# A change to a kernel

A Trainium2 kernel in raw Bass. Each change is traced through the code before it is run; then its result is given, and at the end why.

## The inputs

From the reference program:

~~~python
D_MODEL = 2048
BATCH = 1
SEQ = 256
DEPTH = 2
CHUNK = 64
Q_BLOCK = 128
D_DIFF = D_MODEL // 2
DIFF_HEAD_DIM = 128
DIFF_QK_HALF = DIFF_HEAD_DIM // 2
N_DIFF_HEADS = D_DIFF // DIFF_HEAD_DIM
DIFF_SCALE = 1.0 / math.sqrt(DIFF_QK_HALF)
D_POOL = D_MODEL // 4
POOL_WINDOWS = (2, 4, 8, 16)
N_POOL_GROUPS = len(POOL_WINDOWS)
POOL_GROUP = D_POOL // N_POOL_GROUPS
CONV_CH = D_MODEL // 4
CONV_K = 31
D_IN = 3 * D_DIFF + D_POOL + 2 * CONV_CH
D_MIX = D_DIFF + D_POOL + CONV_CH
D_FF = ((8 * D_MODEL // 3 + 127) // 128) * 128
FFN_CONV_K = 3
RMS_EPS = 1e-6
LN_EPS = 1e-5
kernel_name = "hybrid_diffattn_pool_conformer_convffn"
_drawn_inputs = setup_inputs
def setup_inputs(seed: int = 0) -> dict:
    key = jax.random.key(seed)
    ks = jax.random.split(key, 24)
    f32 = jnp.float32
    nrm = lambda k, shape, scale: jax.random.normal(k, shape, f32) * scale
    L = DEPTH
    return {
        "x": jax.random.normal(ks[0], (BATCH, SEQ, D_MODEL), f32),
        "norm_mix": 1.0 + nrm(ks[1], (L, D_MODEL), 0.05),
        "w_in": nrm(ks[2], (L, D_MODEL, D_IN), D_MODEL ** -0.5),
        "lam_q1": nrm(ks[3], (L, DIFF_QK_HALF), 0.1),
        "lam_k1": nrm(ks[4], (L, DIFF_QK_HALF), 0.1),
        "lam_q2": nrm(ks[5], (L, DIFF_QK_HALF), 0.1),
        "lam_k2": nrm(ks[6], (L, DIFF_QK_HALF), 0.1),
        "diff_head_gain": 1.0 + nrm(ks[7], (L, N_DIFF_HEADS, DIFF_HEAD_DIM), 0.05),
        "pool_w": nrm(ks[8], (L, N_POOL_GROUPS, POOL_GROUP, POOL_GROUP), POOL_GROUP ** -0.5),
        "pool_scale": 1.0 + nrm(ks[9], (L, D_POOL), 0.1),
        "conv_dw_w": nrm(ks[10], (L, CONV_K, CONV_CH), CONV_K ** -0.5),
        "conv_dw_b": nrm(ks[11], (L, CONV_CH), 0.02),
        "conv_ln_g": 1.0 + nrm(ks[12], (L, CONV_CH), 0.05),
        "conv_ln_b": nrm(ks[13], (L, CONV_CH), 0.02),
        "conv_pw_w": nrm(ks[14], (L, CONV_CH, CONV_CH), CONV_CH ** -0.5),
        "conv_pw_b": nrm(ks[15], (L, CONV_CH), 0.02),
        "w_out": nrm(ks[16], (L, D_MIX, D_MODEL), D_MIX ** -0.5),
        "norm_ffn": 1.0 + nrm(ks[17], (L, D_MODEL), 0.05),
        "w_ffn_in": nrm(ks[18], (L, D_MODEL, 2 * D_FF), D_MODEL ** -0.5),
        "ffn_conv_w": nrm(ks[19], (L, FFN_CONV_K, D_FF), FFN_CONV_K ** -0.5),
        "ffn_conv_b": nrm(ks[20], (L, D_FF), 0.02),
        "w_ffn_out": nrm(ks[21], (L, D_FF, D_MODEL), D_FF ** -0.5),
        "final_norm": 1.0 + nrm(ks[22], (D_MODEL,), 0.05),
    }
def setup_inputs(seed=0):
    import zlib
    import numpy as np
    out = dict(_drawn_inputs(seed))
    spreads = {}
    factors = {'conv_dw_b': 3.396, 'conv_ln_b': 7.193, 'conv_pw_b': 4.502, 'ffn_conv_b': 4.652}
    for name, (base, spread) in spreads.items():
        noise = np.random.default_rng([zlib.crc32(name.encode()), seed]).standard_normal(out[name].shape)
        drawn = base * np.exp(spread * noise) if base else spread * noise
        out[name] = __import__('jax').numpy.asarray(drawn.astype(out[name].dtype))
    for name, factor in factors.items():
        out[name] = (out[name] * factor).astype(out[name].dtype)
    return out
~~~

## The kernel

This version passes the check below. Parts that the changes do not touch are left out, as marked.

~~~python
import math
LAYERS = 2
DM = 2048
S = 256
P = 128
KC = DM // P
NH = 8
HALF = 64
CHUNK = 64
FF = 5504
FC = FF // P
POOL_WINDOWS = (2, 4, 8, 16)
CONV_K = 31
PAD = CONV_K - 1
NT = 4
RING = 4
# ... lines 17 to 19 left out
CV, CG, V0, Q0, K0, Q1, K1, V1, PO = range(9)
A_TILES = (4, 4, 2, 4, 4, 4, 4, 2, 4)
A_BANKS = ((0, 1, 2, 3), (5, 6, 7, 0), (4, 5), (1, 2, 3, 0), (4, 5, 6, 7), (1, 2, 3, 0), (1, 2, 3, 0), (2, 3), (0, 1, 2, 3))
# ... lines 23 to 33 left out
TA = [sum(A_TILES[:g]) for g in range(9)]
# ... lines 35 to 37 left out
TD = TT + 2 * NT
TILES = TD + 16
CREDIT = 8
DONE0, SLOT0 = 1, 1
LO0 = 1
P_NF, P_NN, P_HG, P_PS, P_DW = 0, 16, 32, 40, 44
# ... lines 44 to 46 left out
P_LI = P_FF + 4 * FC
NPAR = P_LI + 2
P_LAM = NPAR
K_ND, K_ID, K_ON, K_IC = 0, 256, 384, 512
NCON = K_IC + 4 * 16
# ... lines 52 to 58 stand in the diff
WARM = 9
# ... lines 60 to 66 stand in the diff
    for j in range(CJ):
        ends += [(C0 + 16 * j + 7, TC + 8 * j + 3), (C0 + 16 * j + 15, TC + 8 * j + 7)]
# ... lines 69 to 72 left out
SLOT_INCS = PIECES - len(ENDS)
def slot_count(idx):
# ... lines 75 to 81 stand in the diff
    from concourse import mybir
    from contextlib import ExitStack
    f32, f32r = mybir.dt.float32, mybir.dt.float32r
    ALU, ACT, AX = mybir.AluOpType, mybir.ActivationFunctionType, mybir.AxisListType
    ctx = ExitStack()
    with ctx:
        def sb(name, shape, dt=f32, where=ctx):
            return where.enter_context(nc.sbuf_tensor(name, shape, dt))
# ... lines 90 to 95 stand in the diff
        gains = sb("gains", [P, DM])
# ... lines 97 to 102 stand in the diff
        con = sb("con", [P, NCON])
        par = sb("par", [P, NPAR + 1])
        credit = sb("credit", [P, 2])
# ... lines 106 to 117 stand in the diff
            kT = sb("kT", [P, NH, S], f32, mixers)
            v = sb("v", [P, 2, NH * P], f32, mixers)
            glu = sb("glu", [P, NT, PAD + S], f32, mixers)
# ... lines 121 to 144 stand in the diff
        lam_in, lam_prod = lam_all[:, 0:256], lam_all[:, 256:384]
        quarter_of = [y[:], gt[:, :, 0:S], qT[:, 0:4, :], kT[:, 0:4, :]]
        dist, ident, ones = con[:, K_ND:K_ND + S], con[:, K_ID:K_ID + P], con[:, K_ON:K_ON + P]
# ... lines 148 to 151 left out
        acc_done = sem("acc_done")
        evacuated = sem("evacuated")
# ... lines 154 to 165 left out
        zeros_ready = sem("zeros_ready")
        lam_loaded = sem("lam_loaded")
# ... lines 168 to 174 stand in the diff
        glu_ready = sem("glu_ready")
# ... lines 176 to 182 stand in the diff
        lnstd_ready = sem("lnstd_ready")
        normed = sem("normed")
        swish_ready = sem("swish_ready")
        pw_done = sem("pw_done")
        chi_ready = sem("chi_ready")
        mixc_ready = sem("mixc_ready")
        qkv_ready = sem("qkv_ready")
# ... lines 190 to 202 stand in the diff
        head_rms = sem("head_rms")
        head_scaled = sem("head_scaled")
# ... lines 205 to 233 left out
        class Steps:
# ... lines 235 to 238 left out
            def step(self, ins):
                ins.then_inc(self.sem, 1)
                self.n += 1
            def settle(self, back=0):
                self.eng.wait_ge(self.sem, self.base + self.n - back)
        block = ctx.enter_context(nc.Block())
        @block.sync
        def _(sp):
# ... lines 247 to 254 stand in the diff
                             .rearrange("o p c -> p (o c)")).then_inc(raw_landed[s], 16)
            with sp.Fori(1, LAYERS * PIECES // RING) as r:
# ... lines 257 to 260 left out
            for t in range(2):
                sp.wait_ge(front_scaled[t], 1)
                sp.dma_start(outT[:, t, 0:FRONT], xt[:, t, 0:FRONT]).then_inc(stored[t], 16)
            for t in range(2):
                sp.wait_ge(back_scaled, t + 1)
                sp.dma_start(outT[:, t, FRONT:DM], xt[:, t, FRONT:DM]).then_inc(stored[2 + t], 16)
            for q in range(4):
                sp.wait_ge(stored[q], 16)
        @block.scalar
        def _(act):
            def gain_hi(c, gains):
                nc.scalar.activation(xg[:, c, 0:S], x[:, c, :], ACT.Copy,
# ... lines 273 to 284 stand in the diff
            act.wait_ge(half_landed, 16)
            high_half(0, 0, PIECE // 2, half_hi)
# ... lines 287 to 291 left out
            act.wait_ge(x_loaded[1], 16)
# ... lines 293 to 295 left out
            for l in range(LAYERS):
# ... lines 297 to 314 left out
                def halves(tile, banks, scales=(1.0,) * NT):
                    for i, b in enumerate(banks):
                        act.wait_ge(acc_done, l * TILES + tile + i + 1 + DONE0)
                        nc.scalar.activation(half[:, i, :], ps[b][:, S:2 * S], ACT.Copy,
                                             scale=scales[i]).then_inc(half_ready, 1)
# ... lines 320 to 331 left out
                def rms(n):
                    act.wait_ge(stat_done, l * 2 + n + 1)
                    w = S + 2 if n == 0 else S
                    nc.scalar.activation(rstd[:, 0:w], ps[4][:, 0:w], ACT.Sqrt, bias=eps[:, 0:1],
                                         scale=1.0 / DM).then_inc(rms_ready, 1)
# ... lines 337 to 341 left out
                def at(idx, fn, *args):
                    hooks.setdefault(idx, []).append((fn, args))
# ... lines 344 to 348 left out
                def load_params():
                    act.wait_ge(evacuated, l * TILES + CREDIT)
# ... lines 351 to 355 left out
                def load_pointwise():
                    act.dma_start(pw_sb[:], pww[bass.ds(l, 1)].rearrange("o p c n -> p (o c) n")) \
# ... lines 358 to 361 left out
                def lam_exps():
                    act.wait_ge(params_loaded, (l + 1) * 16)
                    act.wait_ge(lam_dots, l + 1)
                    nc.scalar.activation(sm[:, 0, 0:2], mx[:, 0, 0:2], ACT.Exp).then_inc(lam_exp, 1)
# ... lines 366 to 374 stand in the diff
                def ln_std():
                    act.wait_ge(lnsq_done, l + 1)
                    nc.scalar.activation(y[:, 0, :], MISC, ACT.Sqrt, bias=eps[:, 1:2],
                                         scale=1.0 / (4 * P)).then_inc(lnstd_ready, 1)
                def swish():
                    act.wait_ge(normed, l + 1)
                    for i in range(4):
# ... lines 382 to 389 stand in the diff
                    for b in range(2):
                        for m in range(2):
# ... lines 392 to 404 stand in the diff
                        act.wait_ge(head_done, l * NH + h)
                    nc.scalar.activation(attT[:], AT[:, 0:3 * P], ACT.Copy).then_inc(attT_ready, 1)
                def evac_v(g):
                    act.wait_ge(rstd_ready, l * 2 + 1)
                    hd = 0 if g == V0 else 4 * P
                    for t in range(2):
                        act.wait_ge(acc_done, l * TILES + TA[g] + t + 1 + DONE0)
                        nc.scalar.activation(v[:, t, hd:hd + 4 * P], ps[A_BANKS[g][t]][:], ACT.Copy,
                                             scale=rstd[:, S + t:S + t + 1]).then_inc(evacuated, 1)
                def first_taps():
                    act.wait_ge(params_loaded, (l + 1) * 16)
                    act.wait_ge(glu_ready, l + 1)
                    for i in range(NT):
# ... lines 418 to 437 stand in the diff
                    nc.scalar.activation(hr[:, 4 * q:4 * q + 4, :], hs[:, 4 * q:4 * q + 4, :], ACT.Sqrt,
                                         bias=eps[:, 0:1], scale=1.0 / P).then_inc(head_rms, 1)
                def head_hi(h, region):
                    act.wait_ge(headT_done, l * NH + h + 1)
                    nc.scalar.activation(mix[:, h, 0:S], region, ACT.Copy,
                                         scale=par[:, P_HG + h:P_HG + h + 1]).then_inc(hhi_ready, 1)
                def pool_hi(*tiles):
                    for i in tiles:
                        act.wait_ge(pool_done, l * 4 + i + 1)
                        nc.scalar.activation(mix[:, 8 + i, 0:S], POOLED[i], ACT.Copy,
                                             scale=par[:, P_PS + i:P_PS + i + 1]).then_inc(phi_ready, 1)
                def copy_turned(u):
                    g, t = divmod(u, 2)
                    act.wait_ge(x_turned, u + 1)
                    nc.scalar.activation(xt[:, t, g * COLS:g * COLS + COLS], ps[6 + t][:], ACT.Copy).then_inc(x_copied, 1)
# ... lines 453 to 466 left out
                def gate_taps(j, nt):
                    act.wait_ge(gate_ready, l * FFG + j + 1)
                    for i in range(nt):
                        col = P_FF + (j * NT + i) * 4
                        nc.scalar.activation(y[:, i, :], gt[:, i, 2:S + 2], ACT.Identity,
                                             bias=par[:, bass.ds(col + 3, 1)],
                                             scale=par[:, bass.ds(col + 2, 1)]).then_inc(tap_ready, 1)
                def gate_silu(j, nt):
                    act.wait_ge(taps_done, l * FC + j * NT + nt)
                    nc.scalar.activation(y[:, 0:nt, :], y[:, 0:nt, :], ACT.Silu).then_inc(silu_ready, 1)
                def up_halves(j, tile, nt):
                    act.wait_ge(evacuated, l * TILES + tile + CREDIT)
                    halves(tile, [4 + i for i in range(nt)])
                def hidden_hi(j, nt):
                    act.wait_ge(hid_ready, l * FFG + j + 1)
                    nc.scalar.activation(hidden[:, bass.ds(j * NT, nt), 0:S], half[:, 0:nt, :],
                                         ACT.Copy).then_inc(hidhi_ready, 1)
                for idx, load in ((6, load_params), (7, load_lam), (10, load_pointwise), (12, load_poolw)):
                    at(idx, load)
                for q, (idx, late) in enumerate(((5, B0 + 11), (6, B0 + 19), (7, B0 + 27), (7, C0 + 3))):
                    at(idx, square_quarter, 0, q)
                    at(late, square_quarter, 1, q)
# ... lines 489 to 516 stand in the diff
                    if g not in (V0, V1):
# ... lines 518 to 531 left out
                else:
# ... lines 533 to 535 left out
                    for g in range(3):
# ... lines 537 to 555 stand in the diff
                run(5, C0 + 21)
                with act.Fori(1, CJ) as j:
                    own = {}
                    pair_hooks(lambda k, *f: own.setdefault(k, []).append(f), j, 0, j * 8 + TC, 8, NT)
                    for rel in range(5, 21):
                        old = C0 + rel - RING
                        count = (("tile", l * TILES + j * 8 + ENDS[old] + 1 + DONE0) if old in ENDS else
# ... lines 563 to 572 left out
            nc.scalar.activation(rt[:], rt[:], ACT.Sqrt, bias=eps[:, 0:1], scale=1.0 / DM).then_inc(token_rms, 1)
# ... lines 574 to 576 left out
        def _(dve):
            st = Steps(dve, dve_step)
            step, settle = st.step, st.settle
# ... lines 580 to 602 left out
            for l in range(LAYERS):
# ... lines 604 to 609 left out
                def add_halves(tile, banks, dst, h0, scales=None):
                    for i, b in enumerate(banks):
                        dve.wait_ge(half_ready, l * HALVES + h0 + i + 1)
                        if scales:
                            ins = nc.vector.scalar_tensor_tensor(out=dst[i], in0=ps[b][:, 0:S], scalar=scales[i],
                                                                 in1=half[:, i, :], op0=ALU.mult, op1=ALU.add)
                        else:
                            ins = nc.vector.tensor_tensor(dst[i], ps[b][:, 0:S], half[:, i, :], ALU.add)
# ... lines 618 to 637 left out
                def fold_quarters(n):
# ... lines 639 to 641 left out
                    nc.vector.tensor_tensor(ssq[:], y[:, 0, :], y[:, 1, :], ALU.add).then_inc(ssq_ready, 1)
                def make_glu():
                    dve.wait_ge(gated, l + 1)
                    settle()
                    nc.vector.tensor_tensor(glu[:, :, PAD:], glu[:, :, PAD:], half[:], ALU.mult).then_inc(glu_ready, 1)
                taps = [(k, i) for k in range(1, CONV_K) for i in range(NT)]
                def conv(a, b):
                    for n in range(a, b):
                        k, i = taps[n]
                        w = par[:, P_DW + i * CONV_K + k:P_DW + i * CONV_K + k + 1]
                        if k == 1:
                            dve.wait_ge(first_tap, l * NT + i + 1)
                        else:
                            settle(NT - 1 - (i if k == CONV_K - 1 else 0))
                        ins = nc.vector.scalar_tensor_tensor(out=gt[:, i, 0:S], in0=glu[:, i, k:k + S], scalar=w,
                                                             in1=gt[:, i, 0:S], op0=ALU.mult, op1=ALU.add)
                        if k == CONV_K - 1:
                            ins.then_inc(conv_done, 1)
# ... lines 660 to 668 stand in the diff
                    settle()
# ... lines 670 to 677 stand in the diff
                    t, h = (qT, kT)[g in (K0, K1)], (0 if g in (Q0, K0) else 4)
                    add_halves(TA[g], A_BANKS[g], [t[:, h + i, :] for i in range(NT)], H0[g],
                               HEAD_SCALE[g] if g in HEAD_SCALE else None)
# ... lines 681 to 686 stand in the diff
                    dve.wait_ge(scores_done, l * NH + h + 1)
                    nc.vector.memset(held[:], 0.0)
                    for b in range(2):
                        for m, bank in enumerate((S0, S1)):
                            sl = slice(b * P, P + 2 * P * b)
                            nc.vector.tensor_tensor_reduce(
                                out=E[:, h % 2, m, sl], in0=bank[:, sl], in1=dist[:, P * (1 - b):S],
                                scale=2.0 ** -(h + 1), scalar=3.0e38, op0=ALU.add, op1=ALU.min,
                                accum_out=mx[:, h, 2 * b + m:2 * b + m + 1]).then_inc(max_ready, 1)
                def inverse_sums(h):
# ... lines 697 to 714 stand in the diff
                    settle()
                    dve.wait_ge(head_copied, l * NH + 4 * q + 4)
# ... lines 717 to 723 stand in the diff
                                                   scalar=par[:, P_HG + h:P_HG + h + 1], in1=mix[:, h, 0:S],
                                                   op0=ALU.mult, op1=ALU.subtract).then_inc(mixh_ready, 1)
                def evac_pool():
                    add_halves(TA[PO], A_BANKS[PO], [glu[:, i, PAD:] for i in range(NT)], H0[PO])
                    nc.vector.tensor_tensor(glu[:, :, PAD:], glu[:, :, PAD:], rbc(NT), ALU.mult).then_inc(pool_in, 1)
# ... lines 729 to 733 left out
                def windows():
                    step(nc.vector.tensor_tensor(sums2[:, :, 1:W], glu[:, 0:2, 1:W], glu[:, 0:2, 0:W - 1], ALU.add))
                    settle()
# ... lines 737 to 805 left out
                def gate_taps(j, nt):
                    for k in (1, 0):
                        for i in range(nt):
# ... lines 809 to 813 left out
                            ins = nc.vector.scalar_tensor_tensor(out=y[:, i, :], in0=gt[:, i, k:k + S],
# ... lines 815 to 828 left out
                def hidden_lo(j, nt):
                    dve.wait_ge(hidhi_ready, l * FFG + j + 1)
                    nc.vector.tensor_tensor(hidden[:, bass.ds(j * NT, nt), S:2 * S], half[:, 0:nt, :],
                                            hidden[:, bass.ds(j * NT, nt), 0:S], ALU.subtract).then_inc(hidden_ready, 1)
# ... lines 833 to 836 left out
                def at(idx, fn, *args):
                    hooks.setdefault(idx, []).append((fn, args))
# ... lines 839 to 848 left out
                at(11, inverse_rms, 0)
# ... lines 850 to 869 stand in the diff
                    at(8 * g + 9, evac_qk, g)
# ... lines 871 to 878 left out
                at(76, scale_heads, 1)
# ... lines 880 to 970 left out
        def _(pe):
# ... lines 972 to 974 left out
            for l in range(LAYERS):
# ... lines 976 to 982 left out
                def at(idx, fn, *args):
                    hooks.setdefault(idx, []).append((fn, args))
                def arrived(idx, j=None):
                    pe.wait_ge(lo_ready, l * PIECES + idx + 1 + LO0)
                def group(piece0, tile, free, banks, nk, moving, ready=None, rel0=None, hook=True):
# ... lines 988 to 995 left out
                    for batch in batches:
# ... lines 997 to 1002 left out
                        for n in range(0, len(order), 2):
# ... lines 1004 to 1017 left out
                            for m, (p, blk, k, i) in enumerate(pair):
                                last = low_product(banks[i], (rel0 + p) % RING, blk, moving(k), k == nk - 1)
# ... lines 1020 to 1027 left out
                def v_group(piece0, tile, free, banks):
                    for p in range(8):
# ... lines 1030 to 1034 left out
                        for n, (kk, t) in enumerate(order):
# ... lines 1036 to 1044 left out
                            last = nc.tensor.matmul(bank, xl, wh, start=False, stop=k == KC - 1)
                            if k == KC - 1:
                                last.then_inc(acc_done, 1)
                            elif n == 3:
                                last.then_inc(slot_free, 1)
                        for fn, args in hooks.get(piece0 + p, ()):
                            fn(*args)
                def mm(out, lhsT, rhs, first=True, last=True):
                    return nc.tensor.matmul(out, lhsT, rhs, start=first, stop=last)
                def stats(n):
                    pe.wait_ge(consts_loaded, 16)
                    pe.wait_ge(ssq_ready, l * 2 + n + 1)
                    pe.wait_ge(evacuated, l * TILES + (TC if n else 0) + CREDIT)
                    last = mm(ps[4][:, 0:S], ones, ssq[:])
                    if n == 0:
                        mm(ps[4][:, S:S + 1], ssq[:, 0:P], ones[:, 0:1])
                        last = mm(ps[4][:, S + 1:S + 2], ssq[:, P:S], ones[:, 0:1])
                    last.then_inc(stat_done, 1)
                def ln_sum():
                    pe.wait_ge(presummed, l * 2 + 1)
                    mm(MISC, ones, sq[:, 0, :]).then_inc(lnsum_done, 1)
# ... lines 1066 to 1079 stand in the diff
                    if h == 0:
                        pe.wait_ge(rstd_ready, l * 2 + 1)
                    else:
                        pe.wait_ge(max_ready, 4 * (l * NH + h))
                    for b in range(2):
                        for m, bank in enumerate((S0, S1)):
                            rows = slice(HALF * m, HALF * m + HALF)
                            last = mm(bank[:, b * P:P + 2 * P * b], qT[rows, h, b * P:b * P + P],
                                      kT[rows, h, 0:P * (b + 1)])
                    last.then_inc(scores_done, 1)
                def transpose_att(h):
                    pe.wait_ge(att_ready, l * 16 + 2 * h + 2)
# ... lines 1092 to 1098 stand in the diff
                    if h in (0, 4):
                        pe.wait_ge(evacuated, l * TILES + TA[V0 if h == 0 else V1] + 2 + CREDIT)
                    hd = slice(h * P, h * P + P)
                    mm(OUT[:, 0:P], attT[:, 0:P], v[:, 0, hd])
                    mm(OUT[:, P:S], attT[:, P:2 * P], v[:, 0, hd], True, False)
                    mm(OUT[:, P:S], attT[:, 2 * P:3 * P], v[:, 1, hd], False, True).then_inc(head_done, 1)
                def transpose_head(h, region):
                    pe.wait_ge(head_scaled, l * 16 + 2 * h + 2)
                    if h < 2:
                        pe.wait_ge(max_ready, 4 * (l * NH + NH))
                    elif h < 4:
                        pe.wait_ge(mixh_ready, l * NH + h - 1)
                    else:
                        pe.wait_ge(mixp_ready, l * 4 + h - 3)
                    for b in range(2):
                        last = nc.tensor.transpose(region[:, b * P:b * P + P], qT[:, h, b * P:b * P + P], ident)
                    last.then_inc(headT_done, 1)
                def pool_products(*tiles):
                    pe.wait_ge(poolw_landed, (l + 1) * 16)
                    for i in tiles:
                        pe.wait_ge(pooled_ready, l * 6 + (3 if i < 2 else 6))
                        if i == 0:
                            pe.wait_ge(mixh_ready, l * NH + 4)
                        elif i == 2:
                            pe.wait_ge(mixc_ready, l * 4 + 4)
                        elif i == 3:
                            pe.wait_ge(head_sq, l * 16 + 16)
                        mm(POOLED[i], poolw_sb[:, i, :], half[:, i, :]).then_inc(pool_done, 1)
# ... lines 1127 to 1143 stand in the diff
                    return xg[:, k, :]
# ... lines 1145 to 1147 left out
                for g in range(9):
                    free = [last_tile[b] for b in A_BANKS[g]]
                    if g == V0:
                        pe.wait_ge(rms_ready, l * 2 + 1)
                    if g in (V0, V1):
                        v_group(8 * g, TA[g], free, A_BANKS[g])
                    else:
                        group(8 * g, TA[g], free, A_BANKS[g], KC, x_moving, x_from(0) if g == 0 else None)
                    for i, b in enumerate(A_BANKS[g]):
# ... lines 1157 to 1182 left out
                def turn_x(u):
# ... lines 1184 to 1188 left out
                    for i in range(NT):
                        last = nc.tensor.transpose(ps[6 + t][:, i * P:i * P + P], x[:, 4 * g + i, t * P:t * P + P], ident)
# ... lines 1191 to 1240 left out
    xT = np.ascontiguousarray(a["x"][0].T.reshape(KC, P, S).transpose(1, 0, 2))
# ... lines 1242 to 1291 left out
    return dict(xT=xT, wstream=wstream, params=params, lamv=np.ascontiguousarray(lamv), consts=consts,
                poolw=poolw, pww=pww, gain_rows=np.ascontiguousarray(a["final_norm"].reshape(1, DM)))
# ... lines 1294 to 1305 left out
~~~

## The check

Each version is built for the chip and then run in the instruction-level simulator with its race detector on. The run must end, and the outputs must be finite and agree with the reference within bounds. A version can fail by a data race, a semaphore race, a deadlock, NaN or inf, wrong values, a read of memory that it has not written, or a refusal by the build. The simulator fills memory that was never written with NaN and refuses most reads of bytes that still belong to an earlier tile.

## Change 1, to the kernel above

~~~diff
--- before.py
+++ after.py
@@ -52,7 +52,7 @@
 HEAD_SCALE = {g: tuple(2.0 ** (h + i + 1) for i in range(4)) for g, h in ((Q0, 0), (Q1, 4))}
 SCORE_AT = (41, 44, 47, 50, 57, 60, 62, 65)
 VALUES_AT = (47, 50, 53, 56, 64, 66, 68, 71)
-LN_AT = 60
+LN_AT = 61
 TAPS_AT = dict(zip(range(19, 60), (4, 4, 3, 4, 4, 3, 4, 4, 3, 4, 4, 3, 4, 3, 0, 2, 4, 4, 3, 4, 4, 3, 0, 3, 3, 2, 4, 3, 1, 3,
                                    0, 0, 2, 3, 0, 4, 4, 3, 0, 4, 6)))
 assert sum(TAPS_AT.values()) == (CONV_K - 1) * NT
@@ -60,7 +60,7 @@
 COLS = NT * P
 FRONT = 3 * COLS
 FIRST_X = 4
-X_LOADS = {0: 0, 2: 1, 4: 2, 8: 3, 12: 4}
+X_PARTS = ((0, 2), (2, 2), (4, 2), (6, 2), (8, 4), (12, 4))
 def group_ends():
     ends = [(g * 8 + 7, TA[g] + A_TILES[g] - 1) for g in range(9)]
     ends += [(B0 + 8 * g + 7, TB + 4 * g + 3) for g in range(4)]
@@ -75,7 +75,7 @@
     return idx + 1 - sum(1 for e in ENDS if e <= idx)
 def lam_init(l):
     return 0.8 - 0.6 * math.exp(-0.3 * l)
-STEPS = {"dve": 226, "loop": 5, "pool": 5}
+STEPS = {"dve": 235, "loop": 5, "pool": 5}
 SEEN = {}
 def program(nc, xT, wstream, params, lamv, consts, poolw, pww, gain_rows, outT):
     import concourse.bass as bass
@@ -90,6 +90,7 @@
         def sem(name):
             return ctx.enter_context(nc.semaphore(name))
         x = sb("x", [P, KC, S])
+        sb("offset0", [P, 16])
         with ExitStack() as until_ffn_out:
             xg = sb("xg", [P, KC, 2 * S], f32r, until_ffn_out)
         xt = sb("xt", [P, 2, DM])
@@ -97,6 +98,8 @@
         ss = sb("ss", [P, 2, NT])
         rt = sb("rt", [P, 2])
         sb("rest", [P, KC * 2 * S - 3 * DM - 16])
+        ssq = sb("ssq", [P, S])
+        sb("offset1", [P, 240])
         raw = sb("raw", [P, RING, PIECE])
         whi = sb("whi", [P, RING, PIECE], f32r)
         wlo = sb("wlo", [P, RING, PIECE], f32r)
@@ -106,12 +109,14 @@
         held = sb("held", [P, 2])
         eps = sb("eps", [P, 2])
         rstd = sb("rstd", [P, S + 2])
-        ssq = sb("ssq", [P, S])
         win1 = sb("win1", [P, 2, PAD + S])
         sq = sb("sq", [P, 2, S])
         half = sb("half", [P, NT, S])
         gt = sb("gt", [P, NT, S + 2])
         y = sb("y", [P, NT, S])
+        sb("offset2", [P, 240])
+        until_last_ffn = ExitStack()
+        sb("offset3", [P, 16], f32, until_last_ffn)
         with ExitStack() as mixers:
             mix = sb("mix", [P, KC, 2 * S], f32r, mixers)
             qT = sb("qT", [P, NH, S], f32, mixers)
@@ -121,24 +126,25 @@
             pw_sb = sb("pw_sb", [P, 4, 4 * P], f32, mixers)
             poolw_sb = sb("poolw_sb", [P, 4, P], f32, mixers)
             E = sb("E", [P, 2, 2, 3 * P], f32, mixers)
-            att = sb("att", [P, 3 * P], f32, mixers)
+            att = sb("att", [P, 2, 3 * P], f32, mixers)
             attT = sb("attT", [P, 3 * P], f32, mixers)
             junk = sb("junk", [P, 2, P], f32, mixers)
             win0 = sb("win0", [P, 2, PAD + S], f32, mixers)
             mx = sb("mx", [P, NH, 4], f32, mixers)
             sm = sb("sm", [P, NH, 4], f32, mixers)
             rs = sb("rs", [P, NH, 4], f32, mixers)
+            ratio = sb("ratio", [P, NH, 2], f32, mixers)
             hs = sb("hs", [P, NH, 2], f32, mixers)
             hr = sb("hr", [P, NH, 2], f32, mixers)
-        with ExitStack() as until_last_ffn:
-            hidden0 = sb("hidden0", [P, FC, 2 * S], f32r, until_last_ffn)
-        sb("offset", [P, 496])
+        hidden0 = sb("hidden0", [P, FC, 2 * S], f32r, until_last_ffn)
+        until_last_ffn.close()
         hidden1 = sb("hidden1", [P, FC, 2 * S], f32r)
         hidden_of = (hidden0, hidden1)
         ps = [ctx.enter_context(nc.psum_tensor(f"bank{b}", [P, 512], f32)) for b in range(8)]
         S0, S1, AT = ps[4], ps[5], ps[6]
         OUT = AT[:, 0:S]
         MISC = ps[7][:, 0:S]
+        PWISE = (ps[7][:, 0:S], ps[7][:, S:2 * S])
         POOLED = [ps[4][:, 0:S], ps[5][:, 0:S], MISC, ps[6][:, 0:S]]
         HEADS = POOLED
         lam_all = E[:, 0].rearrange("p m k -> p (m k)")
@@ -168,7 +174,7 @@
         lam_dots = sem("lam_dots")
         lam_exp = sem("lam_exp")
         consts_loaded, gain_loaded = sem("consts_loaded"), sem("gain_loaded")
-        x_loaded = [sem(f"x_loaded{s}") for s in range(5)]
+        x_loaded = [sem(f"x_loaded{s}") for s in range(len(X_PARTS))]
         pointwise_landed, poolw_landed = sem("pointwise_landed"), sem("poolw_landed")
         gate_scaled = sem("gate_scaled")
         gated = sem("gated")
@@ -176,7 +182,6 @@
         conv_done = sem("conv_done")
         presummed = sem("presummed")
         lnsum_done = sem("lnsum_done")
-        mean_ready = sem("mean_ready")
         centred = sem("centred")
         squared = sem("squared")
         lnsq_done = sem("lnsq_done")
@@ -190,13 +195,10 @@
         scores_done = sem("scores_done")
         max_ready = sem("max_ready")
         exp_ready = sem("exp_ready")
-        norms_ready = sem("norms_ready")
-        first_map = sem("first_map")
         att_ready = sem("att_ready")
         attT_done = sem("attT_done")
         attT_ready = sem("attT_ready")
         head_done = sem("head_done")
-        head_inverse = sem("head_inverse")
         head_copied = sem("head_copied")
         first_tap = sem("first_tap")
         head_sq = sem("head_sq")
@@ -247,8 +249,14 @@
             sp.dma_start(par[:, P_NN:P_NN + KC], params[LAYERS][:, 0:KC]).then_inc(gain_loaded, 16)
             sp.dma_start(raw[:, 0, 0:PIECE // 2], wstream[0, :, 0:PIECE // 2]).then_inc(half_landed, 16)
             sp.dma_start(raw[:, 0, PIECE // 2:], wstream[0, :, PIECE // 2:]).then_inc(raw_landed[0], 16)
+            def load_x(part):
+                c, n = X_PARTS[part]
+                sp.dma_start(x[:, c:c + n, :], xT[:, c:c + n, :]).then_inc(x_loaded[part], 16)
             for s in range(1, RING):
+                load_x(s)
                 sp.dma_start(raw[:, s, :], wstream[s, :, :]).then_inc(raw_landed[s], 16)
+            for part in (4, 5):
+                load_x(part)
             def load(r, s):
                 sp.wait_ge(lo_ready, r * RING + (s - RING + 1) + LO0)
                 sp.dma_start(raw[:, s, :], wstream[bass.ds(r * RING + s, 1), :, :]
@@ -273,12 +281,9 @@
                                      scale=par[:, gains + c:gains + c + 1]).then_inc(xhi_ready, 1)
             def high_half(s, a, b, done):
                 nc.scalar.activation(whi[:, s, a:b], raw[:, s, a:b], ACT.Copy).then_inc(done, 1)
-            x_parts = ((0, 2), (2, 2), (4, 4), (8, 4), (12, 4))
-            for s, (c, n) in enumerate(x_parts):
-                act.dma_start(x[:, c:c + n, :], xT[:, c:c + n, :]).then_inc(x_loaded[s], 16)
-                if s == 0:
-                    act.wait_ge(evacuated, CREDIT)
-                    nc.scalar.activation(credit[:, 0:1], eps[:, 0:1], ACT.Copy)
+            act.dma_start(x[:, 0:2, :], xT[:, 0:2, :]).then_inc(x_loaded[0], 16)
+            act.wait_ge(evacuated, CREDIT)
+            nc.scalar.activation(credit[:, 0:1], eps[:, 0:1], ACT.Copy)
             act.wait_ge(gain_loaded, 16)
             act.wait_ge(x_loaded[0], 16)
             gain_hi(0, P_NN)
@@ -366,9 +371,6 @@
                 def sigmoid():
                     act.wait_ge(gate_scaled, l + 1)
                     nc.scalar.activation(half[:], half[:], ACT.Sigmoid).then_inc(gated, 1)
-                def ln_mean():
-                    act.wait_ge(lnsum_done, l + 1)
-                    nc.scalar.activation(y[:, 0, :], MISC, ACT.Copy, scale=1.0 / (4 * P)).then_inc(mean_ready, 1)
                 def ln_square():
                     act.wait_ge(centred, l + 1)
                     nc.scalar.activation(y[:], gt[:, :, 0:S], ACT.Square).then_inc(squared, 1)
@@ -382,8 +384,8 @@
                         nc.scalar.activation(gt[:, i, 0:S], gt[:, i, 0:S], ACT.Silu, bias=par[:, P_LB + i:P_LB + i + 1],
                                              scale=par[:, P_LG + i:P_LG + i + 1]).then_inc(swish_ready, 1)
                 def pw_hi(i):
-                    act.wait_ge(pw_done, l * 4 + i + 1)
-                    nc.scalar.activation(mix[:, 12 + i, 0:S], MISC, ACT.Identity,
+                    act.wait_ge(pw_done, l * 2 + i // 2 + 1)
+                    nc.scalar.activation(mix[:, 12 + i, 0:S], PWISE[i % 2], ACT.Identity,
                                          bias=par[:, P_PB + i:P_PB + i + 1]).then_inc(chi_ready, 1)
                 def exps(h):
                     act.wait_ge(max_ready, 4 * (l * NH + h + 1))
@@ -392,13 +394,6 @@
                             e = E[:, h % 2, m, b * P:P + 2 * P * b]
                             nc.scalar.activation(e, e, ACT.Exp, bias=mx[:, h, 2 * b + m:2 * b + m + 1], scale=-1.0,
                                                  accum_out=sm[:, h, 2 * b + m:2 * b + m + 1]).then_inc(exp_ready, 1)
-                def scale_first(h):
-                    act.wait_ge(norms_ready, l * NH + h + 1)
-                    if h:
-                        act.wait_ge(attT_done, l * NH + h)
-                    for b in range(2):
-                        nc.scalar.activation(att[:, b * P:P + 2 * P * b], E[:, h % 2, 0, b * P:P + 2 * P * b], ACT.Copy,
-                                             scale=rs[:, h, 2 * b:2 * b + 1]).then_inc(first_map, 1)
                 def copy_attT(h):
                     act.wait_ge(attT_done, l * NH + h + 1)
                     if h:
@@ -418,20 +413,13 @@
                         nc.scalar.activation(gt[:, i, 0:S], glu[:, i, 0:S], ACT.Identity,
                                              bias=par[:, P_DB + i:P_DB + i + 1],
                                              scale=par[:, P_DW + i * CONV_K:P_DW + i * CONV_K + 1]).then_inc(first_tap, 1)
-                def scale_heads(a, b):
-                    act.wait_ge(head_inverse, l + 1)
-                    act.wait_ge(head_copied, l * NH + 4)
-                    for h in range(a, b):
-                        for t in range(2):
-                            o = qT[:, h, t * P:t * P + P]
-                            nc.scalar.activation(o, o, ACT.Copy, scale=hr[:, h, t:t + 1]).then_inc(head_scaled, 1)
                 def head_squares(h):
                     act.wait_ge(head_done, l * NH + h + 1)
                     nc.scalar.activation(qT[:, h, :], OUT, ACT.Copy).then_inc(head_copied, 1)
                     if h:
                         act.wait_ge(head_sq, l * 16 + 2 * h)
                     for b in range(2):
-                        nc.scalar.activation(junk[:, b, :], OUT[:, b * P:b * P + P], ACT.Square,
+                        nc.scalar.activation(junk[:, b, :], OUT[:, b * P:b * P + P], ACT.Square, scale=rs[:, h, 2 * b:2 * b + 1],
                                              accum_out=hs[:, h, b:b + 1]).then_inc(head_sq, 1)
                 def heads_rms(q):
                     act.wait_ge(head_sq, l * 16 + 8 * q + 8)
@@ -489,28 +477,23 @@
                 at(11, rms, 0)
                 at(13, lam_exps)
                 at(19, first_taps)
-                for g in (V0, V1):
-                    at(8 * g + 9, evac_v, g)
-                for i in range(4):
-                    at(LN_AT + 12 + i, pw_hi, i)
+                at(8 * V0 + 9, evac_v, V0)
                 for h in range(NH):
                     n = SCORE_AT[h]
+                    at(VALUES_AT[h] + 3, head_squares, h)
                     at(n + 4, exps, h)
-                    at(n + 6, scale_first, h)
                     at(n + 8, copy_attT, h)
-                    at(VALUES_AT[h] + 3, head_squares, h)
-                at(63, heads_rms, 0)
-                at(64, scale_heads, 0, 2)
-                at(65, scale_heads, 2, 4)
                 at(VALUES_AT[7] + 4, heads_rms, 1)
                 at(18, sigmoid)
-                at(LN_AT + 3, ln_mean)
                 at(LN_AT + 4, ln_square)
-                at(LN_AT + 8, ln_std)
-                at(LN_AT + 9, swish)
+                at(70, heads_rms, 0)
+                at(70, ln_std)
+                at(70, swish)
                 for h in range(4):
-                    at(71 + 3 * (h // 2), head_hi, h, HEADS[h % 2])
+                    at(73 + 2 * (h // 2), head_hi, h, HEADS[h % 2])
                     at(79 + h // 2, head_hi, 4 + h, HEADS[h])
+                for i in range(4):
+                    at(73 + 3 * (i // 2), pw_hi, i)
                 at(77, pool_hi, 0, 1)
                 at(78, pool_hi, 2, 3)
                 for g in range(9):
@@ -537,19 +520,20 @@
                         at(D0 + DP * (g + 1) + 3, token_squares, g)
                 act.wait_ge(slot_free, l * SLOT_INCS + SLOT0)
                 hi(2, 2)
-                act.wait_ge(x_loaded[X_LOADS[4]], 16)
+                act.wait_ge(x_loaded[2], 16)
                 act.wait_ge(evacuated, l * TILES + CREDIT - 4)
                 gain_hi(4, P_NN)
                 gain_hi(5, P_NN)
                 act.wait_ge(acc_done, l * TILES + DONE0)
                 hi(3, 3)
+                act.wait_ge(x_loaded[3], 16)
                 gain_hi(6, P_NN)
                 gain_hi(7, P_NN)
-                act.wait_ge(x_loaded[X_LOADS[8]], 16)
+                act.wait_ge(x_loaded[4], 16)
                 for c in range(8, 12):
                     gain_hi(c, P_NN)
                 run(4, 5)
-                act.wait_ge(x_loaded[X_LOADS[12]], 16)
+                act.wait_ge(x_loaded[5], 16)
                 act.wait_ge(evacuated, l * TILES + CREDIT)
                 for c in range(12, KC):
                     gain_hi(c, P_NN)
@@ -660,9 +644,10 @@
                         else:
                             step(ins)
                 def ln_centre():
-                    dve.wait_ge(mean_ready, l + 1)
-                    nc.vector.tensor_tensor(gt[:, :, 0:S], gt[:, :, 0:S], y[:, 0:1, :].to_broadcast([P, NT, S]),
-                                            ALU.subtract).then_inc(centred, 1)
+                    dve.wait_ge(lnsum_done, l + 1)
+                    nc.vector.scalar_tensor_tensor(out=gt[:, :, 0:S], in0=MISC[:, None, :].to_broadcast([P, NT, S]),
+                                                   scalar=-1.0 / (4 * P), in1=gt[:, :, 0:S],
+                                                   op0=ALU.mult, op1=ALU.add).then_inc(centred, 1)
                 def ln_scale():
                     dve.wait_ge(lnstd_ready, l + 1)
                     step(nc.vector.reciprocal(y[:, 1, :], y[:, 0, :]))
@@ -670,8 +655,8 @@
                     nc.vector.tensor_tensor(gt[:, :, 0:S], gt[:, :, 0:S], y[:, 1:2, :].to_broadcast([P, NT, S]),
                                             ALU.mult).then_inc(normed, 1)
                 def pw_lo(i):
-                    dve.wait_ge(chi_ready, l * 4 + i + 1)
-                    nc.vector.scalar_tensor_tensor(out=mix[:, 12 + i, S:2 * S], in0=MISC,
+                    dve.wait_ge(chi_ready, l * 4 + i // 2 * 2 + 2)
+                    nc.vector.scalar_tensor_tensor(out=mix[:, 12 + i, S:2 * S], in0=PWISE[i % 2],
                                                    scalar=par[:, P_PB + i:P_PB + i + 1], in1=mix[:, 12 + i, 0:S],
                                                    op0=ALU.add, op1=ALU.subtract).then_inc(mixc_ready, 1)
                 def evac_qk(g):
@@ -681,6 +666,12 @@
                     scale = HALF ** -0.5 if t is qT else -1.0
                     nc.vector.scalar_tensor_tensor(out=t[:, h:h + 4, :], in0=t[:, h:h + 4, :], scalar=scale,
                                                    in1=rbc(NT), op0=ALU.mult, op1=ALU.mult).then_inc(qkv_ready, 1)
+                def evac_v(g):
+                    hd = 0 if g == V0 else 4 * P
+                    for t in range(2):
+                        dve.wait_ge(acc_done, l * TILES + TA[g] + t + 1 + DONE0)
+                        nc.vector.tensor_scalar(v[:, t, hd:hd + 4 * P], ps[A_BANKS[g][t]][:], rstd[:, S + t:S + t + 1], None,
+                                                ALU.mult).then_inc(evacuated, 1)
                 def maxes(h):
                     if h == 0:
                         dve.wait_ge(consts_loaded, 16)
@@ -697,18 +688,19 @@
                     dve.wait_ge(exp_ready, l * 32 + 4 * h + 4)
                     step(nc.vector.reciprocal(rs[:, h, :], sm[:, h, :]))
                     settle()
-                    r2 = rs[:, h, :].rearrange("p (b m) -> p b m", m=2)[:, :, 1]
-                    nc.vector.tensor_scalar(r2, r2, par[:, P_LAM:P_LAM + 1], None, ALU.mult).then_inc(norms_ready, 1)
+                    sums, inverses = (t[:, h, :].rearrange("p (b m) -> p b m", m=2) for t in (sm, rs))
+                    step(nc.vector.scalar_tensor_tensor(out=ratio[:, h, :], in0=sums[:, :, 0],
+                                                        scalar=par[:, P_LAM:P_LAM + 1], in1=inverses[:, :, 1],
+                                                        op0=ALU.mult, op1=ALU.mult))
                 def combine(h):
+                    settle()
+                    if h > 1:
+                        dve.wait_ge(attT_done, l * NH + h - 1)
                     for b in range(2):
-                        dve.wait_ge(first_map, l * 16 + 2 * h + b + 1)
                         sl = slice(b * P, P + 2 * P * b)
-                        nc.vector.scalar_tensor_tensor(out=att[:, sl], in0=E[:, h % 2, 1, sl],
-                                                       scalar=rs[:, h, 2 * b + 1:2 * b + 2], in1=att[:, sl],
+                        nc.vector.scalar_tensor_tensor(out=att[:, h % 2, sl], in0=E[:, h % 2, 1, sl],
+                                                       scalar=ratio[:, h, b:b + 1], in1=E[:, h % 2, 0, sl],
                                                        op0=ALU.mult, op1=ALU.add).then_inc(att_ready, 1)
-                def inverse_heads():
-                    dve.wait_ge(head_rms, l * 2 + 1)
-                    nc.vector.reciprocal(hr[:, 0:4, :], hr[:, 0:4, :]).then_inc(head_inverse, 1)
                 def scale_heads(q):
                     dve.wait_ge(head_rms, l * 2 + q + 1)
                     step(nc.vector.reciprocal(hr[:, 4 * q:4 * q + 4, :], hr[:, 4 * q:4 * q + 4, :]))
@@ -717,7 +709,8 @@
                     for h in range(4 * q, 4 * q + 4):
                         for b in range(2):
                             o = qT[:, h, b * P:b * P + P]
-                            nc.vector.tensor_scalar(o, o, hr[:, h, b:b + 1], None, ALU.mult).then_inc(head_scaled, 1)
+                            nc.vector.tensor_scalar(o, o, hr[:, h, b:b + 1], rs[:, h, 2 * b:2 * b + 1],
+                                                    ALU.mult, ALU.mult).then_inc(head_scaled, 1)
                 def head_lo(h, region):
                     dve.wait_ge(hhi_ready, l * NH + h + 1)
                     nc.vector.scalar_tensor_tensor(out=mix[:, h, S:2 * S], in0=region,
@@ -850,20 +843,21 @@
                 at(13, scale_conv_values)
                 at(12, lam_products)
                 at(14, lam_and_gains)
-                for i in range(4):
-                    at(LN_AT + 12 + i, pw_lo, i)
                 for h in range(NH):
                     n = SCORE_AT[h]
                     at(n + 3, maxes, h)
                     at(n + 5, inverse_sums, h)
                     at(n + 6, combine, h)
-                at(64, inverse_heads)
+                at(71, scale_heads, 0)
                 at(18, make_glu)
+                at(8 * V1 + 9, evac_v, V1)
                 at(LN_AT + 3, ln_centre)
-                at(LN_AT + 8, ln_scale)
+                at(70, ln_scale)
                 for h in range(4):
-                    at(71 + 3 * (h // 2), head_lo, h, HEADS[h % 2])
+                    at(73 + 2 * (h // 2), head_lo, h, HEADS[h % 2])
                     at(79 + h // 2, head_lo, 4 + h, HEADS[h])
+                for i in range(4):
+                    at(73 + 3 * (i // 2), pw_lo, i)
                 for g in (CV, CG):
                     at(8 * g + 9, evac_c, g)
                 for g in (Q0, K0, Q1, K1):
@@ -1066,14 +1060,15 @@
                 def ln_sq():
                     pe.wait_ge(presummed, l * 2 + 2)
                     mm(MISC, ones, sq[:, 0, :]).then_inc(lnsq_done, 1)
-                def pointwise(d):
-                    if d == 0:
+                def pointwise(pair):
+                    if pair == 0:
                         pe.wait_ge(pointwise_landed, (l + 1) * 16)
                         pe.wait_ge(swish_ready, l * 4 + 4)
                     else:
-                        pe.wait_ge(mixc_ready, l * 4 + d)
-                    for c in range(4):
-                        last = mm(MISC, pw_sb[:, c, d * P:d * P + P], gt[:, c, 0:S], c == 0, c == 3)
+                        pe.wait_ge(mixc_ready, l * 4 + 2)
+                    for d in (2 * pair, 2 * pair + 1):
+                        for c in range(4):
+                            last = mm(PWISE[d % 2], pw_sb[:, c, d * P:d * P + P], gt[:, c, 0:S], c == 0, c == 3)
                     last.then_inc(pw_done, 1)
                 def scores(h):
                     pe.wait_ge(qkv_ready, l * 4 + (2 if h < 4 else 4))
@@ -1092,7 +1087,7 @@
                     if h:
                         pe.wait_ge(head_sq, l * 16 + 2 * h)
                     for n in range(3):
-                        last = nc.tensor.transpose(AT[:, n * P:n * P + P], att[:, n * P:n * P + P], ident)
+                        last = nc.tensor.transpose(AT[:, n * P:n * P + P], att[:, h % 2, n * P:n * P + P], ident)
                     last.then_inc(attT_done, 1)
                 def values(h):
                     pe.wait_ge(attT_ready, l * NH + h + 1)
@@ -1127,17 +1122,17 @@
                 at(8, stats, 0)
                 at(LN_AT, ln_sum)
                 at(LN_AT + 5, ln_sq)
-                for i in range(4):
-                    at(LN_AT + 9 + i, pointwise, i)
                 for h in range(NH):
                     at(SCORE_AT[h] + 5, transpose_att, h)
                     at(VALUES_AT[h], values, h)
                 for h in range(NH):
                     at(SCORE_AT[h], scores, h)
+                for pair in range(2):
+                    at(70 + 2 * pair, pointwise, pair)
                 at(74, pool_products, 0, 1)
                 at(75, pool_products, 2, 3)
                 for h in range(4):
-                    at(68 + 3 * (h // 2), transpose_head, h, HEADS[h % 2])
+                    at(70 + h // 2, transpose_head, h, HEADS[h % 2])
                     at(76 + h // 2, transpose_head, 4 + h, HEADS[h])
                 at(C0 + 6, stats, 1)
                 def x_moving(k):
~~~

### Trace

1. Hunks in order.
- `LN_AT` 60→61; `X_PARTS` (six parts); dve `STEPS` 226→235.
- SBUF: `offset0..3` pads, `ssq` moved, `att` doubled, new `ratio`, `hidden0` placed after `offset3`.
- `PWISE`: the two halves of bank 7; `MISC` is its first half.
- Six `x_loaded`; `mean_ready`, `norms_ready`, `first_map`, `head_inverse` removed.
- x parts 1 to 5 load from SP, part 0 from ACT.
- ACT: `ln_mean`, `scale_first`, `scale_heads` removed; `pw_hi` reads `PWISE`; `head_squares` scales by `rs`; hooks and x waits moved.
- DVE: `ln_centre` reads `MISC`; `pw_lo` in pairs; new `evac_v` for V1; `ratio`; `combine` into `att[:, h % 2]`; `scale_heads` with two pointer scalars; hooks moved.
- PE: `pointwise(pair)`; `transpose_att` reads `att[:, h % 2]`; `transpose_head` 0..3 at 70, 70, 71, 71.

2. Step count. Per layer `inverse_sums` gains one `step` for each of 8 heads, and `scale_heads(0)` adds one reciprocal step. The removed `inverse_heads` had none. 226 + 9 = 235 matches.

3. x loads. The parts cover chunks 0-1, 2-3, 4-5, 6-7, 8-11, 12-15. The waits on `x_loaded[2]`, `[3]`, `[4]`, `[5]` stand before `gain_hi` of 4-5, 6-7, 8-11 and 12-15. `x_loaded[1]` still covers chunks 2-3. Each DMA has its own semaphore, target 16.

4. Arithmetic. `rs[2b] = 1/s0`, `rs[2b+1] = 1/s1`, and `ratio = s0·lam/s1`. So `att = E0 + E1·ratio = s0·(E0/s0 + lam·E1/s1)`. The rows of `OUT` are queries, so `scale=rs[:, h, 2b]` in the square and the second scalar in `scale_heads` remove s0 per row. `ln_centre` gives `gt − sum/512`, as before. Both pointer scalars are fp32, and each new DVE instruction has at most one PSUM input.

5. `ratio`, `att` and `rs`. `ratio[:, h]` is written by a `step` and `combine` opens with `settle()`. Slot `h % 2` was last read by `transpose_att(h-2)`; after it `attT_done` is h−1, which is the wait. For h=2 that is 1, for h=7 it is 6. ACT reads `rs` after `head_done` h+1, which chains back through `attT_ready`, `attT_done`, `att_ready` to `combine`, after the settled reciprocal.

6. `E` slot reuse. `maxes(h+2)` overwrites `E[:, h % 2]`, after `exps(h)` now read only by `combine(h)` on DVE. `combine(h)` at n+6: 47, 50, 53, 56, 63, 66, 68, 71. `maxes(h+2)` at: 50, 53, 60, 63, 65, 68. For h=3 both are at 63 and h=3 registers first. For h=4: `maxes(6)` is at 62+3 = 65, `combine(4)` at 57+6 = 63, correcting the list: `combine` 4..7 sit at 63, 66, 68, 71 and `combine(3)` at 56. So the pairs are 47/50, 50/53, 53/60, 56/63, 63/65, 66/68, read before write on the queue each time. Is completion ordered? `maxes(h+2)` waits `scores_done` h+3. On PE `transpose_att(h)` at n+5 (46, 49, 52, 55, 62, 65) waits `att_ready` 2h+2 and precedes `scores(h+2)` (47, 50, 57, 60, 62, 65), ties registered transpose first. That wait closes it.

7. V1 on DVE, banks 2 and 3. `evac_v(V1)` at 65 raises `evacuated`; `values(4)` at PE 64 waits `TA[V1] + 2 + CREDIT`. DVE up to 65 needs `scores(6)` (PE 62) for `maxes(6)` and `ln_sum` (PE 61) for `ln_centre` at 64; both precede PE 64. `ln_sum` needs conv taps ending at hook 59; the presum lines are left out. With both neighbours on DVE, the order of `evacuated` increments follows one queue. `rstd` is DVE's own write at hook 11.

8. Bank 7, layer norm. `ln_sq` (PE 66) overwrites `MISC`; it waits `presummed` 2, which follows `squared`, then `centred`, raised by the last reader of the mean. `pointwise(0)` waits `swish_ready`, after `normed` and `lnstd_ready`, so `ln_std` has finished reading. The removed `mean_ready` also ordered `ln_square`'s write of `y` after DVE's read of `y[:, 0]`; that read is gone.

9. Bank 7, pointwise. d=0 accumulates fully before d=1's `start`; matmuls complete in order, and the Trainium skill (PSUM — Partial Sum Buffer) says a first matmul clears bits, not data, so columns 0..255 survive. Can ACT and DVE read bank 7 together? `pw_lo(0,1)` wait `chi_ready` 2, `pw_lo(2,3)` wait 4: both ACT reads of the pair are done. `pointwise(1)` waits `mixc_ready` 2; `pw_hi(2)` waits `pw_done` 2; `pool_products` i=2 waits `mixc_ready` 4. Each access is ordered.

10. Deadlock round 70 to 76. A hook n on ACT fires near piece n's preparation, ahead of PE; `rms` at ACT 11 for `stats` at PE 8 shows a lag of 3, and `hi` of a piece needs the slot `RING` back. The dispatch lines are left out.
- PE 70: `transpose_att(7)` needs `combine(7)` at DVE 71, `exps(7)` at ACT 69. `pointwise(0)` needs `swish` (ACT 70) and `ln_scale` (DVE 70). `transpose_head(0,1)` need `scale_heads(0)` at DVE 71, which needs `heads_rms(0)` at ACT 70.
- ACT ≤70 needs PE ≤66 (`head_squares(5)` at 69 on `values(5)` at 66; `ln_std` on `ln_sq` at 66) and DVE 70. All are met.
- PE 71: `values(7)` needs `copy_attT(7)` at ACT 73, which needs PE 70 and `values(6)` at 68. `transpose_head(2,3)` wait `mixh_ready` 1, 2 from `head_lo(0,1)` at DVE 73, after `head_hi(0,1)` at ACT 73, which need only PE 70.
- PE 72: `pointwise(1)` needs `pw_lo(0,1)` at DVE 73, after `pw_hi(0,1)` at ACT 73, needing PE 70. DVE 73 also holds `evac_pool`, needing the end of group PO at piece 71; it registers after `head_lo` and `pw_lo`, and PE's hooks at 71 run after that group's matmuls.
- ACT 74 `head_squares(7)` needs PE 71; ACT 75 `head_hi(2,3)` PE 71; ACT 76 `pw_hi(2,3)` PE 72. `pool_products(0,1)` at PE 74 needs `mixh_ready` 4 from DVE 75.
No printed wait points backwards. Hooks at lag 2 to 4 match the existing pairs.

11. Counts. `head_scaled` now comes only from DVE, 0..7 then 8..15. `exps(h)` and `head_squares` share ACT 50, 53; `head_squares(0)` at 50 needs PE 47, `exps(2)` at 51 feeds `transpose_att(2)` at PE 52. `head_squares(4)` at 67 needs PE 64. `qT[:, h]` scaling in `scale_heads(0)` waits `head_copied` 4.

12. Space. Pads add 16+240+240 floats, 1984 bytes; `hidden1` starts at the old base where it stood 496 floats (1984 bytes) above it. `hidden0` ends 16 floats beyond. The top is therefore 64 bytes higher for layer 0's copy and equal for `hidden1`; the mixers, 1.6 KiB larger, lie under the 88 KiB `hidden`. The full total cannot be formed.

13. Weighing. No certain fault was found. The riskiest new access is the two-engine reading of bank 7, closed by `dve.wait_ge(chi_ready, l * 4 + i // 2 * 2 + 2)` and `pe.wait_ge(mixc_ready, l * 4 + 2)`. Remaining risk lies in the tight hooks at 70 to 73 and the shifted aliasing, partly in lines left out. The version is expected to pass.

Verdict before the run: it passes the check (chance of passing: 66 in 100).

### Result

The version passed the check. It also gave the right result on a Trainium2 chip.

## Why change 1 passed

A near version failed with a data race:

~~~text
PsumBankConflict: PSUM bank conflict (core 0): DVE READ(bank7) and the earlier Activation READ(bank7) both use PSUM bank 7, partitions 0-31, and nothing orders them: the earlier instruction is Activation instruction #207 and engine DVE is only synchronized with Activation instructions through #206.
Prior Instruction I-571 : ACT Activation wait:S[pw_done]>=1 out=[dt.float32r@mix_set+6656:[[8192, 128], [1, 256]]] in=[dt.float32@bank7_set+256:[[512, 128], [1, 256]], dt.float32@par_set+181:[[359, 128], [1, 1]], 1, 0] func=ActivationFunctionType.Identity  update:S[chi_ready]++1
[cut]
~~~

From that version to this one:

~~~diff
--- before.py
+++ after.py
@@ -115,5 +115,5 @@
         gt = sb("gt", [P, NT, S + 2])
         y = sb("y", [P, NT, S])
-        sb("offset2", [P, 264])
+        sb("offset2", [P, 240])
         until_last_ffn = ExitStack()
         sb("offset3", [P, 16], f32, until_last_ffn)
@@ -656,5 +656,5 @@
                                             ALU.mult).then_inc(normed, 1)
                 def pw_lo(i):
-                    dve.wait_ge(chi_ready, l * 4 + i + 1)
+                    dve.wait_ge(chi_ready, l * 4 + i // 2 * 2 + 2)
                     nc.vector.scalar_tensor_tensor(out=mix[:, 12 + i, S:2 * S], in0=PWISE[i % 2],
                                                    scalar=par[:, P_PB + i:P_PB + i + 1], in1=mix[:, 12 + i, 0:S],
~~~

The most fragile place is PSUM bank 7. The change packs two pointwise outputs into it: `PWISE = (ps[7][:, 0:S], ps[7][:, S:2 * S])`. ScalarE reads each half in `pw_hi` and VectorE in `pw_lo`.

The deciding rule is in the Trainium skill (PSUM — Partial Sum Buffer) and agrees with the message: two engines in one bank and quadrant collide, even read against read and on disjoint columns.

The near version waited `chi_ready` at `l * 4 + i + 1`. For l=0, i=0 that is 1, so DVE could read columns 0..255 once `pw_hi(0)` finished, while `pw_hi(1)` still read the other half. The message fits: I-571 waits `pw_done>=1`, reads `bank7_set+256`, raises `chi_ready` and is #207, while DVE is synchronized only through #206. The DVE read is not printed and is likely `pw_lo(0)`.

This version waits `l * 4 + i // 2 * 2 + 2`: 2 for i=0,1 and 4 for i=2,3, after both ScalarE reads of the pair. `pe.wait_ge(mixc_ready, l * 4 + 2)` then holds the next pair's matmuls.

The wait `l * 4 + i + 1` also stood before the change. It was safe there because every tile used `MISC` and `pointwise(d)` waited `mixc_ready` at `l * 4 + d`, so `pw_hi(d)` could not run beside `pw_lo(d-1)`.

The trace in hindsight. Step 9 decided it, with the right cause.

False steps:
- Step 6: the list of `combine` hooks was right, but "For h=3 both are at 63" is false: `combine(3)` is at 56 and only `maxes(5)` at 63. The pairs that the step gives next are right.
- Step 8: "The removed `mean_ready` also ordered": `centred` ordered `ln_square`'s write of `y` after VectorE's read, and it still stands; `mean_ready` only held `ln_centre` behind `ln_mean`.
- Step 10: "ACT ≤70 needs PE ≤66": `copy_attT(6)` is at ACT 70 and needs `transpose_att(6)` at PE 67. That is still before PE 70, so the conclusion holds.
- Step 11: "`head_squares` share ACT 50, 53": `exps` sit at 45, 48, 51, 54, 61, 64, 66, 69; `head_squares` at 50, 53, 56, 59, 67, 69, 71, 74. They share 69.
- Step 12: one `hidden` takes 43 × 512 × 4 = 88,064 bytes, which is 86 KiB and not 88. `hidden1` starts 496 floats above the old base, at the same address as before, and not at the old base.

Steps 7 (presum, and the increment of `evacuated` in `add_halves`), 8 (presum), 10 (dispatch, and the hook of `evac_pool`) and 12 (total) rested on left-out lines. The result settles deadlock, space and aliasing.

To carry over. When a change packs two outputs into one PSUM bank that ScalarE and VectorE both read, check that the second engine's wait covers all of the first engine's reads of that bank that are not themselves held behind the second engine's read, not only the read of its own columns.
